# A change to a kernel

A Trainium2 kernel in Tile for eight cores. Each change is traced through the code before it is run; then its result is given, and at the end why.

## The inputs

From the reference program:

~~~python
D_MODEL = 1024
BATCH = 1
SEQ = 512
DEPTH = 1
HEAD_DIM = 64
N_HEADS = D_MODEL // HEAD_DIM
N_MOBA = N_HEADS // 4
N_FOX = (N_HEADS - N_MOBA) // 2
N_DIL = N_HEADS - N_MOBA - N_FOX
N_ALIBI = N_MOBA + N_DIL
MOBA_BLOCK = 256
MOBA_TOPK = 3
MOBA_QCHUNK = 32
FOX_QBLOCK = 128
DIL_PAIRS = ((128, 1), (512, 4), (2048, 16))
DIL_BLOCK = 128
D_FF = 4 * D_MODEL
QKV_COLS = 3 * D_MODEL
FOX_GATE_COLS = N_FOX * HEAD_DIM
N_IN_COLS = QKV_COLS + N_FOX + FOX_GATE_COLS
W_MOBA = N_MOBA * HEAD_DIM
W_FOX = N_FOX * HEAD_DIM
ATTN_SCALE = HEAD_DIM ** -0.5
EPS = 1e-6
NEG_INF = -1e30
kernel_name = "hymba_moba_fox_dilated_block"
_drawn_inputs = setup_float32
def setup_float32(seed: int = 0) -> dict:
    key = jax.random.key(0)
    ks = jax.random.split(key, 11)
    f32 = jnp.float32
    return {
        "x": jax.random.normal(ks[0], (BATCH, SEQ, D_MODEL), f32),
        "attn_norm": 1.0 + 0.02 * jax.random.normal(ks[1], (DEPTH, D_MODEL), f32),
        "w_in": jax.random.normal(ks[2], (DEPTH, D_MODEL, N_IN_COLS), f32) * D_MODEL ** -0.5,
        "b_forget": 2.0 + 0.5 * jax.random.normal(ks[3], (DEPTH, N_FOX), f32),
        "q_gain": 1.0 + 0.02 * jax.random.normal(ks[4], (DEPTH, N_HEADS, HEAD_DIM), f32),
        "k_gain": 1.0 + 0.02 * jax.random.normal(ks[5], (DEPTH, N_HEADS, HEAD_DIM), f32),
        "out_gain": 1.0 + 0.02 * jax.random.normal(ks[6], (DEPTH, D_MODEL), f32),
        "w_out": jax.random.normal(ks[7], (DEPTH, D_MODEL, D_MODEL), f32) * D_MODEL ** -0.5,
        "mlp_norm": 1.0 + 0.02 * jax.random.normal(ks[8], (DEPTH, D_MODEL), f32),
        "w_up": jax.random.normal(ks[9], (DEPTH, D_MODEL, D_FF), f32) * D_MODEL ** -0.5,
        "w_down": jax.random.normal(ks[10], (DEPTH, D_FF, D_MODEL), f32) * D_FF ** -0.5,
    }
def setup_float32(seed=0):
    import zlib
    import numpy as np
    out = dict(_drawn_inputs(seed))
    spreads = {}
    factors = {'q_gain': 5.286, 'k_gain': 5.007, 'out_gain': 3.959, 'mlp_norm': 3.796}
    for name, (base, spread) in spreads.items():
        noise = np.random.default_rng([zlib.crc32(name.encode()), seed]).standard_normal(out[name].shape)
        drawn = base * np.exp(spread * noise) if base else spread * noise
        out[name] = __import__('jax').numpy.asarray(drawn.astype(out[name].dtype))
    for name, factor in factors.items():
        out[name] = (out[name] * factor).astype(out[name].dtype)
    return out
def setup_inputs():
    return {k: jnp.asarray(v).astype(jnp.bfloat16) for k, v in setup_float32(0).items()}
~~~

## The kernel

This version passes the check below.

~~~python
import numpy as np
from concourse import bass, mybir
BF = mybir.dt.bfloat16
F32 = mybir.dt.float32
FR = mybir.dt.float32r
OP = mybir.AluOpType
ACT = mybir.ActivationFunctionType
AX = mybir.AxisListType
GROUPS = [list(range(8))]
EPS = 1e-6
WIDTH = (256, 256)
BIG = 1e30
def input_shard_spec():
    return {
        "w_up": (None, None, ("core_a", "core_b", "hbm")),
        "w_down": (None, None, "hbm"),
        "w_out": (None, None, "hbm"),
    }
def _tables():
    p = np.arange(128)
    slopes = 2.0 ** (-8.0 * np.arange(1, 11) / 10.0)
    m2 = np.zeros((8, 128, 512), np.float32)
    percore = np.zeros((8, 128, 18), np.float32)
    for r in range(8):
        for diff in range(4):
            d = 128 * diff + p[:, None] - p[None, :]
            c = (d >= 0).astype(np.float32)
            if r >= 5:
                c = ((d >= 0) & (d <= 128)).astype(np.float32)
                c += (d >= 0) & (d % 4 == 0)
                c += (d >= 0) & (d % 16 == 0)
            m2[r, :, (3 - diff) * 128:(4 - diff) * 128] = np.where(c > 0, -np.log(np.maximum(c, 1.0)), BIG)
        percore[r, :, 2 * (r // 2):2 * (r // 2) + 2] = 1.0
        percore[r, :, 8 + r // 2] = 1.0
        if 2 <= r < 5:
            percore[r, :, 12 + r - 2] = 1.0
            percore[r, :, 15] = 1.0
        for h in range(2):
            head = 2 * r + h
            if head < 4:
                percore[r, :, 16 + h] = -slopes[6 + head]
            elif head >= 10:
                percore[r, :, 16 + h] = -slopes[head - 10]
    return m2, percore
def kernel(tc, ins, outs):
    nc = tc.nc
    m2_np, percore_np = _tables()
    tabs = {
        "m2": nc.inline_tensor(m2_np, name="t_m2"),
        "percore": nc.inline_tensor(percore_np, name="t_percore"),
    }
    with tc.sbuf_pool(name="sb", bufs=1) as sb, tc.psum_pool(name="ps", bufs=8) as pp:
        with tc.manual_schedule():
            _body(tc, nc, ins, outs, tabs, sb, pp)
def _body(tc, nc, ins, outs, tabs, sb, pp):
    x = ins["x"][0]
    w_in = ins["w_in"][0]
    def psum(shape, dt=F32):
        return pp.tile(shape, dt, name="ps", tag="ps")
    def exchange(dst, src, stream, **kw):
        with tc.collective(replica_groups=GROUPS, shared_outs=[dst], sems=1, stream=stream) as cx:
            inc = cx.remote_dma_broadcast_einops(dst, src, remote_sem=cx.sems[0], **kw)
            cx.wait_inc(cx.sems[0], inc, acquire=[dst])
    def allgather(dst, src, stream):
        exchange(dst, src, stream, repeat="R p f -> S p R f")
    def alltoall(dst, src, stream):
        exchange(dst, src, stream, rearrange="R p (S j) -> S p R j")
    xt = [sb.tile([128, 1024], BF, name=f"x{t}") for t in range(4)]
    def load_x(t):
        nc.sync.dma_start(out=xt[t][:], in_=x[t * 128:(t + 1) * 128, :])
    pid_act = nc.scalar.partition_id()
    wf = sb.tile([128, 8, 2], BF, name="wf")
    nc.scalar.dma_start(out=wf[:], in_=w_in[:, bass.ds(pid_act * 2 + 3068, 2)].rearrange("(c p) n -> p c n", p=128))
    nc.scalar.preload_act_table_set("natural_log_exp_and_others")
    vecA = sb.tile([8, 128], BF, name="vecA")
    load_x(0)
    load_x(1)
    nc.sync.dma_start(out=vecA[:], in_=ins["attn_norm"][0].rearrange("(c p) -> c p", p=128))
    load_x(2)
    load_x(3)
    wq = sb.tile([128, 8, 128], BF, name="wq")
    wk = sb.tile([128, 8, 128], BF, name="wk")
    wv = sb.tile([128, 8, 128], BF, name="wv")
    percore = sb.tile([128, 18], F32, name="percore")
    bfb = sb.tile([128, 6], BF, name="bfb")
    vec = sb.tile([14, 128], BF, name="vec")
    m2n = sb.tile([128, 512], F32, name="m2n")
    wg = sb.tile([128, 8, 384], BF, name="wg")
    xh = sb.tile([128, 512], BF, name="xh")
    wo = sb.tile([128, 8, 512], BF, name="wo")
    wu = sb.tile([128, 8, 512], BF, name="wu")
    xTb = sb.tile([128, 4, 8, 132], BF, name="xTb")
    pid_pool = nc.gpsimd.partition_id()
    pair_pool = nc.s_assert_within(pid_pool >> 1, 0, 3, skip_runtime_bounds_check_because="partition_id is in range(8)")
    wd_src = ins["w_down"][0].rearrange("(r f p) n -> f p r n", r=8, p=128)
    wd = [sb.tile([128, 8, 512], BF, name=f"wd{f}")[:] for f in range(2)]
    pid_sp = nc.sync.partition_id()
    pair = nc.s_assert_within(pid_sp >> 1, 0, 3, skip_runtime_bounds_check_because="partition_id is in range(8)")
    def w_cols(w, first, c0=0, c1=8):
        nc.sync.dma_start(
            out=w[:, c0:c1, :],
            in_=w_in[c0 * 128:c1 * 128, bass.ds(pid_sp * 128 + first, 128)].rearrange("(c p) n -> p c n", p=128))
    w_cols(wq, 0, 4, 8)
    w_cols(wq, 0, 0, 4)
    nc.sync.dma_start(out=percore[:], in_=tabs["percore"][bass.ds(pid_sp, 1), :, :].rearrange("o p n -> (o p) n"))
    nc.sync.dma_start(out=bfb[:], in_=ins["b_forget"][0:1, :].broadcast_to([128, 6]))
    w_cols(wk, 1024)
    w_cols(wv, 2048)
    nc.sync.dma_start(out=vec[12:13, :], in_=ins["q_gain"][0].rearrange("(r h) d -> r (h d)", h=2)[bass.ds(pid_sp, 1), :])
    nc.sync.dma_start(out=vec[13:14, :], in_=ins["k_gain"][0].rearrange("(r h) d -> r (h d)", h=2)[bass.ds(pid_sp, 1), :])
    nc.sync.dma_start(out=vec[0:8, :], in_=ins["out_gain"][0].rearrange("(c p) -> c p", p=128))
    nc.sync.dma_start(out=vec[8:12, :], in_=ins["mlp_norm"][0].rearrange("(c p) -> c p", p=128)[bass.ds((pid_sp & 1) * 4, 4), :])
    def late_loads():
        nc.sync.dma_start(out=m2n[:], in_=tabs["m2"][bass.ds(pid_sp, 1), :, :].rearrange("o p n -> (o p) n"))
        nc.sync.dma_start(out=wg[:], in_=w_in[:, 3078:3462].rearrange("(c p) n -> p c n", p=128))
        nc.sync.dma_start(out=xh[:], in_=x[bass.ds(pair * 128, 128), bass.ds((pid_sp & 1) * 512, 512)])
        nc.sync.dma_start(out=wo[:], in_=ins["w_out"][0].rearrange("(c p) n -> p c n", p=128))
        nc.sync.dma_start(out=wu[:], in_=ins["w_up"][0].rearrange("(c p) n -> p c n", p=128))
        nc.sync.dma_start(out=wd[0], in_=wd_src[0])
    ident = sb.tile([128, 128], BF, name="ident")
    nc.gpsimd.memset(ident[:], 1.0)
    nc.gpsimd.affine_select(ident[:], ident[:], pattern=[[-1, 128]], compare_op=OP.is_equal, fill=0.0, base=0, channel_multiplier=1)
    ident = ident[:]
    wsrc = sb.tile([128, 512], BF, name="wsrc")
    nc.vector.memset(wsrc[:], 0.5)
    def warm(n, width=512):
        pw = psum([128, 512])
        for i in range(n):
            nc.tensor.matmul(pw[:, 0:width], lhsT=wsrc[:, 0:128], rhs=wsrc[:, 0:width], start=True, stop=True)
    eps_t = sb.tile([128, 1], F32, name="eps_t")
    nc.vector.memset(eps_t[:], EPS)
    blk = sb.tile([128, 128], BF, name="blk")
    nc.vector.memset(blk[:], 0.0)
    for h in range(2):
        nc.vector.memset(blk[64 * h:64 * h + 64, 64 * h:64 * h + 64], 1.0 / 64)
    epsr = sb.tile([128, 128], FR, name="epsr")
    nc.vector.tensor_copy(epsr[:], eps_t[:].broadcast_to([128, 128]))
    qz = sb.tile([128, 2, 512], FR, name="qz")
    for h in range(2):
        nc.vector.tensor_scalar(qz[64 - 64 * h:128 - 64 * h, h, :], wsrc[64 - 64 * h:128 - 64 * h, :], 0.0, None, OP.mult)
    crr = sb.tile([128, 512], FR, name="crr")
    nc.vector.tensor_scalar(crr[:], wsrc[:], 0.0, None, OP.mult)
    selr = sb.tile([128, 2, 128], FR, name="selr")
    nc.gpsimd.tensor_tensor(selr[:], ident[:, 0:2].unsqueeze(2).broadcast_to([128, 2, 128]), ident[:, 32:34].unsqueeze(2).broadcast_to([128, 2, 128]), OP.add)
    flz = sb.tile([128, 4, 128], FR, name="flz")
    nc.gpsimd.tensor_scalar(flz[:].rearrange("p t n -> p (t n)"), wsrc[:], 0.0, None, OP.mult)
    upb = sb.tile([128, 512], F32, name="upb")
    nc.gpsimd.memset(upb[:], 1.0)
    nc.gpsimd.affine_select(upb[:], upb[:], pattern=[[1, 512]], compare_op=OP.is_ge, fill=0.0, base=0, channel_multiplier=-1)
    xT = sb.tile([128, 8, 512], FR, name="xT", tag="xT")
    wqr = [sb.tile([128, 4, 128], FR, name=f"wqr{a}") for a in range(2)]
    wkr = sb.tile([128, 8, 128], FR, name="wkr")
    wvb = sb.tile([128, 8, 128], BF, name="wvb")
    gA = sb.tile([128, 8], F32, name="gA")
    def scaled(eng, dst, src, c0=0, c1=8):
        n = src.shape[2]
        eng.tensor_tensor(dst[:, c0:c1, :], src[:, c0:c1, :], gA[:, c0:c1].unsqueeze(2).broadcast_to([128, c1 - c0, n]), OP.mult)
    def transpose_x(t):
        pst = psum([128, 8, 128], BF)
        for c in range(8):
            nc.tensor.transpose(pst[:, c, :], xt[t][:, c * 128:(c + 1) * 128], ident)
        return pst
    psG = []
    def gram(t):
        if t % 2 == 0:
            psG.append(psum([128, 2, 132]))
        for c in range(8):
            o = 128 * (t < 2)
            nc.tensor.matmul(psG[t // 2][:, t % 2, o:132], lhsT=xTb[:, t, c, 0:128], rhs=xTb[:, t, c, o:132], start=c == 0, stop=c == 7)
    ssx = sb.tile([128, 4], F32, name="ssx")
    fsum = sb.tile([128, 4, 2], F32, name="fsum")
    def gram_stats(t):
        if t >= 2:
            junk = sb.tile([128, 128], BF, name="junkg", bufs=2)
            nc.vector.tensor_tensor_reduce(junk[:], psG[t // 2][:, t % 2, 0:128], ident, 1.0, 0.0, OP.mult, OP.add, accum_out=ssx[:, t:t + 1])
        if t % 2 == 1:
            nc.vector.tensor_reduce(fsum[:, t - 1:t + 1, :], psG[t // 2][:, :, 128:132].rearrange("p t (a h) -> p t h a", a=2), AX.X, OP.add)
    for t in range(2):
        junkx = sb.tile([128, 1024], BF, name="junkx", bufs=1)
        nc.scalar.activation(junkx[:], xt[t][:], ACT.Square, accum_out=ssx[:, t:t + 1])
    warm(4)
    pst0 = transpose_x(0)
    nc.vector.tensor_copy(xTb[:, 0, :, 0:128], pst0[:])
    nc.gpsimd.tensor_copy(xT[:, :, 0:128], xTb[:, 0, :, 0:128])
    psA = psum([128, 8], BF)
    nc.tensor.transpose(psA[:], vecA[:], ident[0:8, 0:8])
    nc.vector.tensor_copy(gA[:], psA[:])
    pst1 = transpose_x(1)
    nc.scalar.copy(xTb[:, 1, :, 0:128], pst1[:])
    nc.gpsimd.tensor_copy(xT[:, 0:4, 128:256], xTb[:, 1, 0:4, 0:128])
    nc.scalar.copy(xT[:, 4:8, 128:256], pst1[:, 4:8, :])
    pst2 = transpose_x(2)
    wfg = sb.tile([128, 8, 2], F32, name="wfg")
    nc.vector.tensor_tensor(wfg[:], wf[:], gA[:].unsqueeze(2).broadcast_to([128, 8, 2]), OP.mult)
    gA4 = gA[:].unsqueeze(1).unsqueeze(3).broadcast_to([128, 4, 8, 2])
    nc.vector.tensor_tensor(xTb[:, :, :, 128:130], wf[:].unsqueeze(1).broadcast_to([128, 4, 8, 2]), gA4, OP.mult)
    nc.vector.tensor_tensor(xTb[:, :, :, 130:132], wfg[:].unsqueeze(1).broadcast_to([128, 4, 8, 2]), xTb[:, :, :, 128:130], OP.subtract)
    gram(0)
    pst3 = transpose_x(3)
    nc.vector.tensor_copy(xTb[:, 2, :, 0:128], pst2[:])
    nc.gpsimd.tensor_copy(xT[:, 0:4, 256:384], xTb[:, 2, 0:4, 0:128])
    nc.scalar.copy(xT[:, 4:8, 256:384], pst2[:, 4:8, :])
    nc.vector.tensor_copy(xTb[:, 3, :, 0:128], pst3[:])
    nc.gpsimd.tensor_copy(xT[:, 0:4, 384:512], xTb[:, 3, 0:4, 0:128])
    nc.scalar.copy(xT[:, 4:8, 384:512], pst3[:, 4:8, :])
    for t in range(1, 4):
        gram(t)
    bfs3 = sb.tile([128, 3, 2], F32, name="bfs3")
    nc.gpsimd.tensor_tensor(bfs3[:], bfb[:].rearrange("p (a h) -> p a h", h=2), percore[:, 12:15].unsqueeze(2).broadcast_to([128, 3, 2]), OP.mult)
    bfs = sb.tile([128, 2], F32, name="bfs")
    nc.gpsimd.tensor_tensor(bfs[:], bfs3[:, 0, :], bfs3[:, 1, :], OP.add)
    nc.gpsimd.tensor_tensor(bfs[:], bfs[:], bfs3[:, 2, :], OP.add)
    for a in (1, 0):
        nc.vector.tensor_tensor(wqr[a][:], wq[:, 4 * a:4 * a + 4, :], gA[:, 4 * a:4 * a + 4].unsqueeze(2).broadcast_to([128, 4, 128]), OP.mult)
    late_loads()
    for t in range(4):
        gram_stats(t)
    vx = sb.tile([128, 4], F32, name="vx")
    nc.vector.tensor_scalar(vx[:], ssx[:], 1.0 / 1024, EPS, OP.mult, OP.add)
    dgv = sb.tile([128, 4, 128], FR, name="dgv")
    rstd = sb.tile([128, 4], F32, name="rstd")
    nc.scalar.activation(rstd[:], vx[:], ACT.Ln)
    nc.scalar.activation(rstd[:], rstd[:], ACT.Exp, scale=-0.5)
    for c in (6, 7):
        nc.scalar.activation(wkr[:, c, :], wk[:, c, :], ACT.Copy, scale=gA[:, c:c + 1])
    nc.vector.tensor_tensor(dgv[:], ident.unsqueeze(1).broadcast_to([128, 4, 128]), vx[:].unsqueeze(2).broadcast_to([128, 4, 128]), OP.mult)
    fl = sb.tile([128, 4, 2], F32, name="fl")
    nc.vector.tensor_tensor(fl[:], fsum[:], rstd[:].unsqueeze(2).broadcast_to([128, 4, 2]), OP.mult)
    nc.vector.tensor_tensor(fl[:], fl[:], bfs[:].unsqueeze(1).broadcast_to([128, 4, 2]), OP.add)
    fa = sb.tile([128, 4, 2], F32, name="fa")
    nc.vector.scalar_tensor_tensor(fa[:], fl[:], -1.0, fl[:], OP.mult, OP.max)
    upr = sb.tile([128, 512], FR, name="upr")
    scaled(nc.gpsimd, wkr, wk, 0, 3)
    scaled(nc.gpsimd, wkr, wk, 3, 6)
    nc.gpsimd.tensor_copy(upr[:], upb[:])
    scaled(nc.gpsimd, wvb, wv)
    psmq = psum([128, 512])
    psmk = [psum([128, 256])]
    psk = [psum([128, 256])]
    psd = [psum([128, 256])]
    psmk.append(psum([128, 256]))
    psq = psum([128, 512])
    psk.append(psum([128, 256]))
    psd.append(psum([128, 256]))
    dgr = dgv[:].rearrange("p t n -> p (t n)")
    for c in (4, 5, 6, 7, 0, 1, 2, 3):
        nc.tensor.matmul(psq[:], lhsT=wqr[c // 4][:, c % 4, :], rhs=xT[:, c, :], start=c == 4, stop=c == 3)
    def k_proj(a, cs):
        for c in cs:
            nc.tensor.matmul(psk[a][:], lhsT=wkr[:, c, :], rhs=xT[:, c, a * 256:a * 256 + 256], start=c == 0, stop=c == 5)
    def rstd_row(rr, ps):
        nc.scalar.activation(rr, ps[:], ACT.Ln)
        nc.scalar.activation(rr, rr, ACT.Exp, scale=-0.5)
    sqq = sb.tile([128, 512], BF, name="sqq")
    sqk = sb.tile([128, 2, 256], BF, name="sqk")
    rrq = sb.tile([128, 512], F32, name="rrq")
    rrk = sb.tile([128, 512], F32, name="rrk")
    kT = sb.tile([128, 512], FR, name="kT")
    nc.scalar.activation(sqq[:], psq[:], ACT.Square)
    nc.scalar.activation(fa[:], fa[:], ACT.Exp, scale=-1.0)
    nc.scalar.activation(fa[:], fa[:], ACT.Ln, bias=1.0)
    nc.vector.scalar_tensor_tensor(fl[:], fl[:], 0.0, fa[:], OP.min, OP.subtract)
    nc.vector.scalar_tensor_tensor(flz[:, :, 0:2], fl[:], percore[:, 15:16], percore[:, 16:18].unsqueeze(1).broadcast_to([128, 4, 2]), OP.mult, OP.add)
    rjunk = sb.tile([128, 4], F32, name="rjunk")
    rown = sb.tile([128, 1], F32, name="rown")
    nc.vector.tensor_tensor_reduce(rjunk[:], rstd[:], percore[:, 8:12], 1.0, 0.0, OP.mult, OP.add, accum_out=rown[:])
    def decay(a):
        b = a * 256
        for t in range(2 * a + 2):
            o = max(0, t * 128 - b)
            nc.tensor.matmul(psd[a][:, o:256], lhsT=flz[:, t, :], rhs=upr[:, b + o - t * 128:b + 256 - t * 128], start=t == 0, stop=t == 2 * a + 1)
    def decay_hi(a):
        nc.vector.tensor_copy(crr[0:2, a * 256:a * 256 + 256], psd[a][0:2, :])
    def decay_lo(a):
        nc.vector.tensor_tensor(crr[32:34, a * 256:a * 256 + 256], psd[a][0:2, :], crr[0:2, a * 256:a * 256 + 256], OP.subtract)
    def q_norm():
        nc.vector.scalar_tensor_tensor(qz[0:64, 0, :], psq[0:64, :], gq8[0:64, :], rrq[0:64, :], OP.mult, OP.mult)
    def k_norm(a):
        b = slice(a * 256, a * 256 + 256)
        nc.vector.scalar_tensor_tensor(kT[:, b], psk[a][:], cols[:, 13:14], rrk[:, b], OP.mult, OP.mult)
    k_proj(0, (0, 1, 2, 6, 7, 3, 4, 5))
    nc.tensor.matmul(psmq[:], lhsT=epsr[:], rhs=dgr, start=True, stop=False)
    nc.tensor.matmul(psmq[:], lhsT=blk[:], rhs=sqq[:], start=False, stop=True)
    nc.scalar.activation(sqk[:, 0, :], psk[0][:], ACT.Square)
    rstd_row(rrq[:], psmq)
    psV = psum([128, 14], BF)
    nc.tensor.transpose(psV[:], vec[:], ident[0:14, 0:14])
    decay(0)
    cols = sb.tile([128, 14], F32, name="cols")
    nc.vector.tensor_copy(cols[:], psV[:])
    gq8 = sb.tile([128, 1], F32, name="gq8")
    nc.vector.tensor_scalar(gq8[:], cols[:, 12:13], -0.125, None, OP.mult)
    decay_hi(0)
    decay_lo(0)
    k_proj(1, (0, 1, 2))
    nc.tensor.matmul(psmk[0][:], lhsT=epsr[:], rhs=dgr[:, 0:256], start=True, stop=False)
    nc.tensor.matmul(psmk[0][:], lhsT=blk[:], rhs=sqk[:, 0, :], start=False, stop=True)
    rstd_row(rrk[:, 0:256], psmk[0])
    k_proj(1, (6, 7, 3, 4, 5))
    nc.scalar.activation(sqk[:, 1, :], psk[1][:], ACT.Square)
    q_norm()
    qs = sb.tile([128, 512], F32, name="qs")
    nc.scalar.activation(qs[64:128, :], psq[64:128, :], ACT.Copy, scale=gq8[64:128, :])
    k_norm(0)
    decay(1)
    decay_hi(1)
    decay_lo(1)
    nc.tensor.matmul(psmk[1][:], lhsT=epsr[:], rhs=dgr[:, 256:512], start=True, stop=False)
    xoT = sb.tile([128, 8, 128], BF, name="xoT")
    nc.gpsimd.tensor_tensor(
        xoT[:], xTb[:, bass.ds(pair_pool, 1), :, 0:128].rearrange("p o c n -> p (o c) n"),
        gA[:].unsqueeze(2).broadcast_to([128, 8, 128]), OP.mult)
    for a in (0, 256):
        nc.gpsimd.tensor_tensor(qz[64:128, 1, a:a + 256], qs[64:128, a:a + 256], rrq[64:128, a:a + 256], OP.mult)
    identr = sb.tile([128, 128], FR, name="identr")
    nc.gpsimd.tensor_copy(identr[:], ident)
    psv = [psum([128, 2, 128])]
    vsb = sb.tile([128, 4, 2, 65], BF, name="vsb")
    nc.gpsimd.memset(vsb[:, :, :, 64:65], 1.0)
    def v_proj(t, c0=0, c1=8):
        for c in range(c0, c1):
            nc.tensor.matmul(psv[t // 2][:, t % 2, :], lhsT=xTb[:, t, c, 0:128], rhs=wvb[:, c, :], start=c == 0, stop=c == 7)
    def v_scale(t):
        nc.scalar.activation(vsb[:, t, :, 0:64], psv[t // 2][:, t % 2, :].rearrange("p (h d) -> p h d", h=2), ACT.Copy, scale=rstd[:, t:t + 1])
    nc.tensor.matmul(psmk[1][:], lhsT=blk[:], rhs=sqk[:, 1, :], start=False, stop=True)
    rstd_row(rrk[:, 256:512], psmk[1])
    v_proj(0, 0, 4)
    for c in (0, 5):
        nc.gpsimd.tensor_tensor(wo[:, c:c + 2, :], wo[:, c:c + 2, :], cols[:, c:c + 2].unsqueeze(2).broadcast_to([128, 2, 512]), OP.mult)
    sg = sb.tile([128, 384], F32, name="sg")
    nmx = sb.tile([128, 8], F32, name="nmx")
    rsum = sb.tile([128, 2], F32, name="rsum")
    osb = sb.tile([128, 4, 2, 128], BF, name="osb")
    blocks = [(0, 1), (0, 0), (1, 1), (1, 0), (0, 3), (0, 2), (1, 3), (1, 2)]
    probs, probsT, pO = {}, {}, {}
    def scores(i):
        h, qt = blocks[i]
        n = 128 * (qt + 1)
        pS = psum([128, 512])
        nc.tensor.matmul(pS[:, :n], lhsT=selr[:, h, :], rhs=crr[:, 0:n], start=True, stop=False)
        nc.tensor.matmul(pS[:, :n], lhsT=qz[:, h, qt * 128:(qt + 1) * 128], rhs=kT[:, 0:n], start=False, stop=True)
        ns = sb.tile([128, 512], F32, name="ns", bufs=6)
        nc.vector.tensor_tensor_reduce(ns[:, :n], pS[:, :n], m2n[:, 512 - n:512], 1.0, 3e38, OP.add, OP.min, accum_out=nmx[:, i:i + 1])
        pt = sb.tile([128, 512], BF, name="probs", bufs=8)
        nc.scalar.activation(pt[:, :n], ns[:, :n], ACT.Exp, bias=nmx[:, i:i + 1], scale=-1.0, accum_out=rsum[:, qt - 2:qt - 1] if i >= 6 else None)
        probs[i] = pt
    def flip(i, copy=nc.vector.tensor_copy):
        h, qt = blocks[i]
        psP = psum([128, 4, 128], BF)
        for kt in range(qt + 1):
            nc.tensor.transpose(psP[:, kt, :], probs[i][:, kt * 128:(kt + 1) * 128], ident)
        pT = sb.tile([128, 4, 128], BF, name="probsT", bufs=8)
        copy(pT[:, 0:qt + 1, :], psP[:, 0:qt + 1, :])
        probsT[i] = pT
    def values(i):
        h, qt = blocks[i]
        half = 2 * h + (qt >= 2) * h
        if half not in pO:
            pO[half] = psum([128, 4, 65])
        for kt in range(qt + 1):
            nc.tensor.matmul(pO[half][:, qt, :], lhsT=probsT[i][:, kt, :], rhs=vsb[:, kt, h, :], start=kt == 0, stop=kt == qt)
    recs = {}
    def recip(h, t0, t1):
        rec = sb.tile([128, t1 - t0], F32, name=f"rec{h}{t0}")
        nc.vector.reciprocal(rec[:], pO[2 * h][:, t0:t1, 64] if h == 0 or t1 <= 2 else rsum[:])
        for t in range(t0, t1):
            recs[h, t] = rec[:, t - t0:t - t0 + 1]
        return rec
    def normalise(h, t0, t1, u1=2, rec=None):
        n = t1 - t0
        rec = recip(h, t0, t1) if rec is None else rec
        nc.vector.tensor_tensor(
            osb[:, t0:t1, 0:u1, 64 * h:64 * h + 64], pO[2 * h + (t1 > 2) * h][:, t0:t1, 0:64].unsqueeze(2).broadcast_to([128, n, u1, 64]),
            rec[:].unsqueeze(2).unsqueeze(3).broadcast_to([128, n, u1, 64]), OP.mult)
    def gates(c0, c1):
        for c in range(c0, c1):
            nc.tensor.matmul(psg[:], lhsT=xoT[:, c, :], rhs=wg[:, c, :], start=c == 0, stop=c == 7)
    scores(0)
    scores(1)
    v_proj(0, 4, 8)
    v_proj(1, 0, 4)
    k_norm(1)
    scores(2)
    scores(3)
    v_proj(1, 4, 8)
    v_scale(0)
    scores(4)
    v_scale(1)
    scores(5)
    flip(0)
    scores(6)
    flip(1)
    scores(7)
    flip(2)
    flip(3)
    psv.append(psum([128, 2, 128]))
    v_proj(2)
    flip(4)
    v_proj(3)
    flip(5)
    v_scale(2)
    v_scale(3)
    values(0)
    values(1)
    values(2)
    values(3)
    flip(6)
    flip(7)
    rec12 = recip(1, 2, 4)
    rec10 = recip(1, 0, 2)
    for t in (0, 1):
        nc.scalar.activation(
            osb[:, t, :, 64:128], pO[2][:, t, 0:64].unsqueeze(1).broadcast_to([128, 2, 64]), ACT.Copy, scale=recs[1, t])
    values(4)
    values(5)
    values(6)
    values(7)
    rec0 = recip(0, 0, 4)
    normalise(0, 0, 4, 1, rec0)
    nc.scalar.copy(osb[:, :, 1, 0:64], osb[:, :, 0, 0:64])
    normalise(1, 2, 4, 2, rec12)
    psg = psum([128, 384])
    gates(0, 8)
    nc.vector.tensor_scalar(sg[:], psg[:], rown[:], -80.0, OP.mult, OP.max)
    oin = sb.tile([128, 8, 128], BF, name="oin")
    alltoall(oin[:], osb[:].rearrange("p t u c -> p (t u c)"), "a")
    wd23 = sb.tile([128, 2, 8, 512], BF, name="wd23", tag="xT")
    wd += [wd23[:, 0], wd23[:, 1]]
    nc.gpsimd.dma_start(out=wd[1], in_=wd_src[1])
    nc.gpsimd.dma_start(out=wd[2][:, 0:2], in_=wd_src[2][:, 0:2])
    nc.scalar.activation(sg[:], sg[:], ACT.Exp, scale=-1.0)
    warm(10)
    of = oin[:].rearrange("p r d -> p (r d)")
    ss3 = sb.tile([128, 3], F32, name="ss3")
    junk3 = sb.tile([128, 1024], BF, name="junk3")
    bounds = ((0, 256), (256, 640), (640, 1024))
    for g in (1, 0, 2):
        a, b = bounds[g]
        if g == 1:
            nc.scalar.activation(junk3[:, a:b], of[:, a:b], ACT.Square, scale=float((b - a) ** -0.5), accum_out=ss3[:, g:g + 1])
        else:
            nc.vector.tensor_tensor_reduce(junk3[:, a:b], of[:, a:b], of[:, a:b], 1.0 / (b - a), 0.0, OP.mult, OP.add, accum_out=ss3[:, g:g + 1])
    nc.scalar.activation(sg[:], sg[:], ACT.Ln, bias=1.0)
    nc.scalar.activation(ss3[:], ss3[:], ACT.Ln, bias=eps_t[:])
    nc.scalar.activation(ss3[:], ss3[:], ACT.Exp, scale=-0.5)
    nc.scalar.activation(sg[:], sg[:], ACT.Exp, scale=-1.0)
    dg3 = sb.tile([128, 3, 128], BF, name="dg3")
    ofg = sb.tile([128, 384], BF, name="ofg")
    for g in (0, 2, 1):
        if g == 1:
            nc.vector.tensor_tensor(ofg[:], of[:, 256:640], sg[:], OP.mult)
        nc.vector.tensor_scalar(dg3[:, g, :], ident, ss3[:, g:g + 1], None, OP.mult)
    oT = sb.tile([128, 8, 128], BF, name="oT")
    order = (0, 1, 5, 6, 7, 2, 3, 4)
    psT = [psum([128, n, 128]) for n in (4, 1, 2, 1)]
    base = (0, 4, 5, 7)
    for n, c in enumerate(order):
        b = 0 if n < 4 else (1 if n < 5 else (2 if n < 7 else 3))
        g = 0 if c < 2 else (1 if c < 5 else 2)
        src = ofg[:, (c - 2) * 128:(c - 1) * 128] if g == 1 else of[:, c * 128:(c + 1) * 128]
        nc.tensor.matmul(psT[b][:, n - base[b], :], lhsT=src, rhs=dg3[:, g, :], start=True, stop=True)
    nc.scalar.copy(oT[:, 0:4, :], psT[0][:])
    nc.scalar.activation(oT[:, 7, :], psT[3][:, 0, :], ACT.Copy, scale=cols[:, 4:5])
    for b, c0, w in ((1, 7, 1), (2, 2, 2)):
        nc.vector.tensor_tensor(oT[:, base[b]:base[b] + w, :], psT[b][:], cols[:, c0:c0 + w].unsqueeze(2).broadcast_to([128, w, 128]), OP.mult)
    pieces = ((0, 1), (1, 2), (2, 4))
    hall = []
    x2T = [sb.tile([128, 2, 128], FR, name=f"x2T{a}") for a in range(2)]
    psy = [psum([128, k1 - k0, 128]) for k0, k1 in pieces]
    def project(q, n0, n1):
        k0, k1 = pieces[q]
        for k in range(k0, k1):
            cs = slice(k * 128, (k + 1) * 128)
            if n0 == 0:
                nc.tensor.matmul(psy[q][:, k - k0, :], lhsT=xh[:, cs], rhs=ident, start=True, stop=False)
            for n8 in range(n0, n1):
                nc.tensor.matmul(psy[q][:, k - k0, :], lhsT=wo[:, order[n8], cs], rhs=oT[:, n8, :], start=False, stop=n8 == 7)
    project(0, 0, 5)
    project(1, 0, 5)
    for q, (k0, k1) in enumerate(pieces):
        n = k1 - k0
        project(q, 0 if q == 2 else 5, 8)
        a2 = sb.tile([128, n, 128], BF, name=f"a2{q}")
        nc.vector.tensor_tensor(a2[:], psy[q][:], cols[:, 8 + k0:8 + k1].unsqueeze(2).broadcast_to([128, n, 128]), OP.mult)
        nc.scalar.copy(x2T[k0 // 2][:, k0 % 2:k0 % 2 + n, :], psy[q][:])
        hq = sb.tile([128, 8, n * 128], BF, name=f"hall{q}")
        allgather(hq[:], a2[:].rearrange("p c f -> p (c f)"), "ab"[q % 2])
        hall.append(hq)
    nc.gpsimd.dma_start(out=wd[2][:, 2:8], in_=wd_src[2][:, 2:8])
    nc.gpsimd.dma_start(out=wd[3][:, :, 0:WIDTH[0]], in_=wd_src[3][:, :, 0:WIDTH[0]])
    psr = psum([128, 512])
    def rows(k0):
        for k in range(k0, k0 + 2):
            nc.tensor.matmul(psr[:, k * 128:(k + 1) * 128], lhsT=x2T[k // 2][:, k % 2, :], rhs=identr[:], start=True, stop=True)
    rows(0)
    hsend = [sb.tile([128, 4, 2, 130 if f == 0 else 128], BF, name=f"hs{f}") for f in range(4)]
    hrecv = [sb.tile([128, 8, 130 if f == 0 else 128], BF, name=f"hr{f}") for f in range(4)]
    def residual():
        rows(2)
        ssh = sb.tile([128, 1], F32, name="ssh")
        junkr = sb.tile([128, 512], BF, name="junkr")
        nc.scalar.activation(junkr[:], psr[:], ACT.Square, accum_out=ssh[:])
        x2r = sb.tile([128, 512], F32, name="x2r")
        nc.scalar.copy(x2r[:], psr[:])
        shi = sb.tile([128, 1], BF, name="shi")
        nc.vector.tensor_copy(shi[:], ssh[:])
        slo = sb.tile([128, 1], BF, name="slo")
        nc.vector.tensor_tensor(slo[:], ssh[:], shi[:], OP.subtract)
        for i, s in enumerate((shi, slo)):
            nc.vector.tensor_copy(hsend[0][:].rearrange("p t u n -> p (t u) n")[:, :, 128 + i:129 + i], s[:].unsqueeze(1).broadcast_to([128, 8, 1]))
        return x2r
    pus = [psum([128, 512]) for f in range(4)]
    def up(f, q):
        k0, k1 = pieces[q]
        for j in range(2):
            for k in range(k0, k1):
                nc.tensor.matmul(
                    pus[f][:], lhsT=wu[:, 4 * j + k, f * 128:(f + 1) * 128],
                    rhs=hall[q][:].rearrange("p (i j) (o n) -> p j o i n", j=2, o=k1 - k0)[:, j, k - k0],
                    start=q == 0 and j == 0, stop=q == 2 and j == 1 and k == 3)
    for f in range(4):
        up(f, 0)
    x2r = residual()
    def send(f):
        rl = sb.tile([128, 512], F32, name="rl", bufs=2)
        nc.scalar.activation(rl[:], pus[f][:], ACT.Relu)
        rv = rl[:].rearrange("p (i n) -> p i n", i=4)
        nc.vector.tensor_tensor(hsend[f][:, :, 0, 0:128], rv, rv, OP.mult)
        nc.scalar.activation(hsend[f][:, :, 1, 0:128], rv, ACT.Square)
        alltoall(hrecv[f][:], hsend[f][:].rearrange("p t u n -> p (t u n)"), "ab"[f % 2])
        if f == 3:
            nc.gpsimd.dma_start(out=wd[3][:, :, WIDTH[0]:512], in_=wd_src[3][:, :, WIDTH[0]:512])
    for f, q in ((0, 1), (1, 1), (2, 1), (0, 2), (1, 2), (3, 1), (2, 2), (3, 2)):
        up(f, q)
        if q == 2:
            send(f)
    r2 = sb.tile([128, 1], F32, name="r2")
    s8 = sb.tile([128, 8, 2], F32, name="s8")
    nc.vector.tensor_tensor(s8[:], hrecv[0][:, :, 128:130], percore[:, 0:8].unsqueeze(2).broadcast_to([128, 8, 2]), OP.mult)
    nc.vector.tensor_reduce(r2[:], s8[:], AX.XY, OP.add)
    nc.vector.tensor_scalar(r2[:], r2[:], 1.0 / 1024, EPS, OP.mult, OP.add)
    nc.vector.reciprocal(r2[:], r2[:])
    pzs = {}
    order = [[(0, 0), (1, 0), (0, 1), (0, 2), (0, 3)], [(1, 1), (1, 2), (1, 3)]]
    def down(a, f):
        if f == 0:
            pzs[a] = psum([128, WIDTH[a]])
        c0 = WIDTH[0] * a
        for r in range(8):
            nc.tensor.matmul(pzs[a][:], lhsT=hrecv[f][:, r, 0:128], rhs=wd[f][:, r, c0:c0 + WIDTH[a]], start=f == 0 and r == 0, stop=f == 3 and r == 7)
    for a in range(2):
        n = WIDTH[a]
        c0, c1 = WIDTH[0] * a, WIDTH[0] * a + n
        for aa, f in order[a]:
            down(aa, f)
        pz = pzs[a]
        fin = sb.tile([128, n], BF, name=f"fin{a}")
        nc.vector.scalar_tensor_tensor(fin[:], pz[:, 0:n], r2[:], x2r[:, c0:c1], OP.mult, OP.add)
        ev = sb.tile([128, 8, n], BF, name=f"ev{a}")
        allgather(ev[:], fin[:], "ab"[a])
        if a == 0:
            ev0 = ev
            continue
        mark = sb.tile([128, 1], F32, name="mark")
        nc.scalar.copy(mark[:], fin[:, 0:1])
        for (eng, evs, c0), j in (((nc.scalar, ev0, 0), 0), ((nc.scalar, ev0, 0), 1), ((nc.sync, ev, n), 0), ((nc.scalar, ev, n), 1)):
            eng.dma_start(
                out=outs[0][0].rearrange("(i p) (j d) -> j p i d", p=128, j=2)[j][:, :, c0:c0 + n],
                in_=evs[:].rearrange("p (i j) d -> j p i d", j=2)[j])
~~~

## The check

Each version is built for the chip and then run in the instruction-level simulator with its race detector on. The run must end, and the outputs must be finite and agree with the reference within bounds. A version can fail by a data race, a semaphore race, a deadlock, NaN or inf, wrong values, a read of memory that it has not written, or a refusal by the build. The simulator fills memory that was never written with NaN and refuses most reads of bytes that still belong to an earlier tile. Tile gives a tile its slot at its first write; tiles of one tag take their slots in the order in which the code first writes them, while other ready work may be reordered; a deadlock over slots is found when the kernel is built. The race detector takes semaphore waits and drains, with what follows from them, as order. Queue order serves between TensorE's matmuls and transposes, except in the row-tile case below; on another engine it does not order a compute instruction's write after an earlier compute instruction's read, whatever the distance. It also counts as data races, when nothing orders them, two engines on one PSUM bank and 32-partition quadrant, reads included; two matmuls from different row tiles of one tiling mode into one bank and quadrant; and two Pool instructions in which different Q7 cores both read or both write the same 16 partitions, the cores being counted from each operand's start partition. A wait on an engine's compute instruction covers its earlier compute instructions. Most reads of SBUF or PSUM bytes last written under another tensor's name are refused, padding included.

## Change 1, to the kernel above

~~~diff
--- before.py
+++ after.py
@@ -431,6 +431,7 @@
     nc.scalar.activation(sg[:], sg[:], ACT.Exp, scale=-1.0)
     warm(10)
     of = oin[:].rearrange("p r d -> p (r d)")
+    nc.vector.tensor_scalar(sg[:], sg[:], 1.0, None, OP.add)
     ss3 = sb.tile([128, 3], F32, name="ss3")
     junk3 = sb.tile([128, 1024], BF, name="junk3")
     bounds = ((0, 256), (256, 640), (640, 1024))
@@ -440,15 +441,12 @@
             nc.scalar.activation(junk3[:, a:b], of[:, a:b], ACT.Square, scale=float((b - a) ** -0.5), accum_out=ss3[:, g:g + 1])
         else:
             nc.vector.tensor_tensor_reduce(junk3[:, a:b], of[:, a:b], of[:, a:b], 1.0 / (b - a), 0.0, OP.mult, OP.add, accum_out=ss3[:, g:g + 1])
-    nc.scalar.activation(sg[:], sg[:], ACT.Ln, bias=1.0)
     nc.scalar.activation(ss3[:], ss3[:], ACT.Ln, bias=eps_t[:])
     nc.scalar.activation(ss3[:], ss3[:], ACT.Exp, scale=-0.5)
-    nc.scalar.activation(sg[:], sg[:], ACT.Exp, scale=-1.0)
     dg3 = sb.tile([128, 3, 128], BF, name="dg3")
     ofg = sb.tile([128, 384], BF, name="ofg")
+    nc.gpsimd.tensor_tensor(ofg[:], of[:, 256:640], sg[:], OP.divide)
     for g in (0, 2, 1):
-        if g == 1:
-            nc.vector.tensor_tensor(ofg[:], of[:, 256:640], sg[:], OP.mult)
         nc.vector.tensor_scalar(dg3[:, g, :], ident, ss3[:, g:g + 1], None, OP.mult)
     oT = sb.tile([128, 8, 128], BF, name="oT")
     order = (0, 1, 5, 6, 7, 2, 3, 4)
~~~

### Trace

1. The diff, hunk by hunk.
- Hunk 1 adds `nc.vector.tensor_scalar(sg[:], sg[:], 1.0, None, OP.add)` on VectorE, in place over `sg` ([128, 384] F32, SBUF), after `of = ...` and before the `ss3` loop.
- Hunk 2 removes the ScalarE `Ln` with bias 1.0 and the `Exp` with scale -1.0 over `sg`.
- Hunk 2 also removes the VectorE multiply into `ofg` inside the `g` loop, and adds `nc.gpsimd.tensor_tensor(ofg[:], of[:, 256:640], sg[:], OP.divide)` before that loop. No pool tag, PSUM tile or semaphore is named.

2. The arithmetic. Before: `sg = Exp(-g)`, then `Ln(sg + 1)`, then `Exp(-that)`, which is 1/(1+e^-g); `ofg = of * sg`. After: `sg = e^-g + 1`, `ofg = of / sg`. These are the same value. Is the range safe? `nc.vector.tensor_scalar(sg[:], psg[:], rown[:], -80.0, OP.mult, OP.max)` keeps g at or above -80, so e^-g is at most about 5.5e34, below the fp32 limit; the sum is at least 1. No division by zero and no inf. For large g, e^-g tends to 0 and the divisor to 1. Closed by the -80.0 clamp.

3. Who writes `sg` before the new add? `nc.scalar.activation(sg[:], sg[:], ACT.Exp, scale=-1.0)` on ScalarE, then the add on VectorE reads and writes it, then GpSimd reads it. Each crossing is a read-after-write on a tile that the dependency tracking sees, so waits are generated. `manual_schedule` fixes the order of issue; semaphores still come from tile accesses. The in-place add has input and output on exactly the same elements, so even a 2-port mode, splitting both alike, reads each element before writing it. No later writer of `sg` exists. Closed.

4. The GpSimd operands. `ofg` is BF in SBUF, `of` is a view of `oin`, BF in SBUF, `sg` F32 in SBUF. No PSUM operand, so the Trainium skill's PSUM page rule that GpSimd cannot touch PSUM is kept. All start at partition 0 and have shape [128, 384]: `of[:, 256:640]` is 384 wide, contiguous. Mixed dtypes on a GpSimd `tensor_tensor` already appear in `nc.gpsimd.tensor_tensor(xoT[:], xTb..., gA...)`, BF by F32 into BF.

5. Is `OP.divide` legal on GpSimd `tensor_tensor`? The kernel uses `OP.mult` and `OP.add` there, never divide. The Trainium skill does not say whether the Pool's elementwise add path extends to divide, nor does any printed line refuse it. The GPSIMD page describes a software loop on cores with an fp32 path, which gives no ground for a refusal. This stays a residual risk for the build. If accepted, is the operand order right? `in0` is `of`, `in1` is `sg`, following `OP.subtract` used as first minus second in `psd - crr`; so of/sg.

6. Pool-to-Pool neighbours. Before the divide, Pool issues `nc.gpsimd.dma_start(out=wd[1], ...)` and `wd[2][:, 0:2]`; the next, after it, are the `a2` allgather sends and `wd[2][:, 2:8]`. Does a Pool core conflict arise? The divide reads and writes with all three operands at partition 0, so core k keeps partitions 16k to 16k+15 for each; no compute instruction adjacent on Pool uses another start. The DMA destinations lie in `wd` and `wd23`, disjoint from `of`, `sg`, `ofg`. Between the divide and its neighbours, closed by the partition-0 starts.

7. Does `oin` arrive before the Pool read? `alltoall(oin[:], ...)` ends with `cx.wait_inc(cx.sems[0], inc, acquire=[dst])`, and `oin` is the acquired tile. The earlier readers were ScalarE and VectorE; a Pool reader is a new engine. The acquire is tied to the tile and not to an engine name in the printed lines, so Pool's read depends on it as the others do. How the helper realises this is not printed. Other Pool reads of received data do not appear. Mild residual risk.

8. Removed instructions and their waits. The matmul `lhsT=src` with `src = ofg[...]` for g == 1 now waits on Pool instead of VectorE for `ofg`. `dg3[:, 1, :]` is still written in the loop. `ss3` keeps its `Ln` and `Exp`, with the table set preloaded. Could a cycle arise? The divide waits on VectorE's add, which waits on ScalarE's Exp issued before `warm(10)`; VectorE's add does not wait on Pool. TensorE waits on Pool, and Pool's next collective send follows `a2`, after those matmuls. Issue order agrees everywhere. Closed.

9. Precision: `ofg` is rounded to BF as before; fp32 divide replaces Ln/Exp table error, so closeness is no worse. Space: no tile added.

10. Weighing: no data race, value change or cycle follows. The riskiest new access is Pool's divide, reading `oin` and `sg`; `acquire=[dst]` and the tile dependency on the VectorE add close it. The one unsettled point is whether the build accepts divide on Pool. The forecast is a pass, a refusal being the runner-up.

Verdict before the run: it passes the check (chance of passing: 80 in 100).

### Result

The version was refused by the build.

~~~text
AssertionError: tensor_tensor on nc.gpsimd: divide with in0 dt.bfloat16, in1 dt.float32 and out dt.bfloat16 has no Pool-engine datapath: with a floating-point out the Pool engine runs only pow, or add, subtract and mult on floating-point inputs (neuron-cc: NCC_IBIR766 "the Pool engine only supports pow/add/subtract/mult for float TensorTensor", or NCC_IXCG966 / NCC_IXCG083 when in0 is a 32- or 64-bit integer); use nc.vector.tensor_tensor
~~~

## Trying a fix

The message refuses the added `nc.gpsimd.tensor_tensor(ofg[:], of[:, 256:640], sg[:], OP.divide)`: in0 is `of` in bfloat16, in1 is `sg` in float32, out is `ofg` in bfloat16, and with a floating-point out the Pool engine runs only pow, add, subtract and mult. Step 5 raised the question but took the software loop as no ground for a refusal. The repair has to form of / (1 + e^-g) without a Pool divide. Moving the divide to VectorE would also give up the Pool product. Taking the reciprocal of `sg` on VectorE, after the add, leaves Pool a mult, with the dtypes the `xoT` product already uses, and keeps ScalarE's second `Ln` and `Exp` removed. The other printed Pool `tensor_tensor` calls use only add and mult.

~~~diff
--- before.py
+++ after.py
@@ -433,4 +433,5 @@
     of = oin[:].rearrange("p r d -> p (r d)")
     nc.vector.tensor_scalar(sg[:], sg[:], 1.0, None, OP.add)
+    nc.vector.reciprocal(sg[:], sg[:])
     ss3 = sb.tile([128, 3], F32, name="ss3")
     junk3 = sb.tile([128, 1024], BF, name="junk3")
@@ -446,5 +447,5 @@
     dg3 = sb.tile([128, 3, 128], BF, name="dg3")
     ofg = sb.tile([128, 384], BF, name="ofg")
-    nc.gpsimd.tensor_tensor(ofg[:], of[:, 256:640], sg[:], OP.divide)
+    nc.gpsimd.tensor_tensor(ofg[:], of[:, 256:640], sg[:], OP.mult)
     for g in (0, 2, 1):
         nc.vector.tensor_scalar(dg3[:, g, :], ident, ss3[:, g:g + 1], None, OP.mult)
~~~

Both forms are printed elsewhere: an in-place float32 reciprocal on `r2`, and a Pool mult of bfloat16 by float32 into bfloat16 for `xoT`. The divisor lies between 1 and about 5.5e34, so its reciprocal is at least about 1.8e-35, a normal float32. No tile is added, and the tile accesses order add, reciprocal and product. What remains is Pool's first read of `oin` after the exchange, covered by `acquire=[dst]`. A pass is likely. Chance of passing: 92 in 100.

The patched version passed the check.

The run confirms that Pool accepts the `OP.mult` of bfloat16 by float32 into bfloat16 and that the values stay within bounds; it was not made on a chip. The patch cures the fault for the check and keeps the product on Pool, but gives up the direct divide for a reciprocal and a product. "ScalarE's second `Ln` and `Exp`" miscounts: the change removed the one `Ln` over `sg` and the second of its two `Exp`. Whether VectorE accepts divide here was not tried.

## Why change 1 failed

The message gives the deciding rule: for a floating-point output, Pool's `tensor_tensor` has a short list of operations, and divide is not on it. The build stops there, before any question of value, order or space. Before the change this product was an `OP.mult` on VectorE, and the kernel's Pool `tensor_tensor` calls used only `OP.mult` and `OP.add`, which are on the list.

On a chip. The build refuses this version, so no program exists and nothing reaches a chip.

The trace in hindsight. Step 5 went wrong. It asked the right question and noted that the kernel uses only `OP.mult` and `OP.add` in its Pool `tensor_tensor` calls, then said that the software loop "gives no ground for a refusal". Programmable cores were taken as a sign that divide would be accepted, but a software loop runs only what its code implements. Step 10 kept a refusal as the runner-up and put a pass well above it. Nothing printed supported a Pool divide, so the doubt deserved more weight.

Step 7 called the acquire a mild residual risk. `cx.wait_inc` makes this core's later reads of the buffers in `acquire=` wait for the count, on whichever engine they run. The Pool read of `oin` is therefore covered, and the patched version, which keeps that read, passed. The step's list of readers leaves out TensorE, whose matmuls take `of[:, c * 128:(c + 1) * 128]` for the chunks outside `ofg`; the same wait covers them.

Step 5 also cites `psd - crr` as support for operand order. That instruction is on VectorE, so it shows the convention there only.

To carry over. When an elementwise operation moves to Pool, check the operation together with its input and output dtypes against what that engine runs: for a `tensor_tensor` with a floating-point output, only pow, or add, subtract and mult on floating-point inputs, so a divide has to be rewritten, here as a reciprocal on VectorE and a mult on Pool.
